# A change to a kernel

A Trainium2 kernel in Tile. Each change is traced through the code before it is run; then its result is given, and at the end why.

## The inputs

From the reference program:

~~~python
D_MODEL = 2048
BATCH = 1
SEQ = 256
DEPTH = 1
SSM_WIDTH = D_MODEL // 2
SSM_GROUP = 16
SSM_GROUPS = SSM_WIDTH // SSM_GROUP
SSM_STATE = 64
DT_MIN = 0.001
DT_MAX = 0.1
ATTN_HEADS = 8
HEAD_DIM = 128
ATTN_WIDTH = ATTN_HEADS * HEAD_DIM
MOBA_BLOCK = 256
MOBA_TOPK = 3
Q_BLOCK = 128
REL_BUCKETS = 32
REL_MAX_DIST = 128
D_FF = 4 * D_MODEL
N_MOD = 6
EPS = 1e-6
NEG_INF = -1e30
IN_WIDTH = SSM_WIDTH + 3 * ATTN_WIDTH + 2 * D_MODEL
kernel_name = "hybrid_s5_moba_gated_block"
_drawn_inputs = setup_inputs
def setup_inputs(seed: int = 0) -> dict:
    key = jax.random.key(seed)
    ks = jax.random.split(key, 24)
    f32 = jnp.float32
    nrm = lambda k, shape, s: jax.random.normal(k, shape, f32) * s
    n_idx = jnp.arange(SSM_STATE, dtype=f32)
    a_re = -0.5 + nrm(ks[4], (DEPTH, SSM_GROUPS, SSM_STATE), 0.01)
    a_im = math.pi * n_idx + nrm(ks[5], (DEPTH, SSM_GROUPS, SSM_STATE), 0.01)
    log_dt = jax.random.uniform(ks[6], (DEPTH, SSM_GROUPS), f32,
                                math.log(DT_MIN), math.log(DT_MAX))
    return {
        "x": nrm(ks[0], (BATCH, SEQ, D_MODEL), 1.0),
        "c": nrm(ks[1], (BATCH, D_MODEL), 1.0),
        "rel_bias": nrm(ks[2], (REL_BUCKETS, ATTN_HEADS), 0.5),
        "w_ada": nrm(ks[3], (DEPTH, D_MODEL, N_MOD * D_MODEL), 0.5 * D_MODEL ** -0.5),
        "b_ada": nrm(ks[7], (DEPTH, N_MOD * D_MODEL), 0.02),
        "norm_mix_g": 1.0 + nrm(ks[8], (DEPTH, D_MODEL), 0.02),
        "w_in": nrm(ks[9], (DEPTH, D_MODEL, IN_WIDTH), D_MODEL ** -0.5),
        "ssm_a_re": a_re,
        "ssm_a_im": a_im,
        "ssm_log_dt": log_dt,
        "ssm_b_re": nrm(ks[10], (DEPTH, SSM_GROUPS, SSM_STATE, SSM_GROUP), (2 * SSM_GROUP) ** -0.5),
        "ssm_b_im": nrm(ks[11], (DEPTH, SSM_GROUPS, SSM_STATE, SSM_GROUP), (2 * SSM_GROUP) ** -0.5),
        "ssm_c_re": nrm(ks[12], (DEPTH, SSM_GROUPS, SSM_GROUP, SSM_STATE), (2 * SSM_STATE) ** -0.5),
        "ssm_c_im": nrm(ks[13], (DEPTH, SSM_GROUPS, SSM_GROUP, SSM_STATE), (2 * SSM_STATE) ** -0.5),
        "ssm_d": nrm(ks[14], (DEPTH, SSM_WIDTH), 1.0),
        "w_glu": nrm(ks[15], (DEPTH, SSM_WIDTH, SSM_WIDTH), SSM_WIDTH ** -0.5),
        "b_glu": nrm(ks[16], (DEPTH, SSM_WIDTH), 0.02),
        "w_proj_ssm": nrm(ks[17], (DEPTH, SSM_WIDTH, D_MODEL), SSM_WIDTH ** -0.5),
        "w_proj_attn": nrm(ks[18], (DEPTH, ATTN_WIDTH, D_MODEL), ATTN_WIDTH ** -0.5),
        "w_out": nrm(ks[19], (DEPTH, D_MODEL, D_MODEL), D_MODEL ** -0.5),
        "norm_mlp_g": 1.0 + nrm(ks[20], (DEPTH, D_MODEL), 0.02),
        "w_ff1": nrm(ks[21], (DEPTH, D_MODEL, D_FF), D_MODEL ** -0.5),
        "w_ff2": nrm(ks[22], (DEPTH, D_FF, D_MODEL), D_FF ** -0.5),
        "norm_final_g": 1.0 + nrm(ks[23], (D_MODEL,), 0.02),
    }
def setup_inputs(seed=0):
    import zlib
    import numpy as np
    out = dict(_drawn_inputs(seed))
    spreads = {}
    factors = {'rel_bias': 3.412,
     'norm_mix_g': 8.0,
     'ssm_a_re': 64.0,
     'ssm_a_im': 64.0,
     'ssm_log_dt': 64.0,
     'ssm_b_re': 64.0,
     'ssm_b_im': 64.0,
     'ssm_c_re': 64.0,
     'ssm_c_im': 64.0,
     'w_glu': 2.732,
     'b_glu': 64.0,
     'norm_mlp_g': 6.184,
     'norm_final_g': 8.323}
    for name, (base, spread) in spreads.items():
        noise = np.random.default_rng([zlib.crc32(name.encode()), seed]).standard_normal(out[name].shape)
        drawn = base * np.exp(spread * noise) if base else spread * noise
        out[name] = __import__('jax').numpy.asarray(drawn.astype(out[name].dtype))
    for name, factor in factors.items():
        out[name] = (out[name] * factor).astype(out[name].dtype)
    return out
~~~

## The kernel

This version passes the check below. Parts that the changes do not touch are left out, as marked.

~~~python
import math
from contextlib import ExitStack
import numpy as np
import concourse.bacc as bacc
import concourse.bass as bass
import concourse.tile as tile
from concourse import mybir
from concourse.bass_utils import run_bass_kernel_spmd as _run
from concourse.masks import make_identity
F32 = mybir.dt.float32
F32R = mybir.dt.float32r
I32 = mybir.dt.int32
AF = mybir.ActivationFunctionType
OP = mybir.AluOpType
AX = mybir.AxisListType
P = 128
S = 256
D = 2048
KT = D // P
DFF = 8192
H = 8
# ... lines 22 to 34 left out
VL = 383
# ... lines 36 to 43 left out
class Kern:
    def __init__(self, ctx, tc, a, out):
# ... lines 46 to 48 left out
        self.big = e(tc.tile_pool(name="big", bufs=1))
        self.wp = e(tc.tile_pool(name="wp", bufs=3))
        self.ps = e(tc.tile_pool(name="ps", bufs=1, space=bass.MemoryType.PSUM))
        self.dr = e(tc.tile_pool(name="dr", bufs=1, space=bass.MemoryType.DRAM))
        self.bg = []
        self.credit = 0.0
        self.rate = 0.0
    def bank(self, name):
        return self.ps.tile([P, 512], F32, name=name, tag="mm", bufs=5)
    def aux(self, name):
        return self.ps.tile([P, 512], F32, name=name, tag="ax", bufs=3)
# ... lines 60 to 66 stand in the diff
    def flush(self):
        while self.bg:
            self.bg.pop(0)()
    def load(self, src, kt, c0):
        w = self.wp.tile([P, 2, 1024], F32, name="wraw", tag="wraw", bufs=3)
        self.nc.sync.dma_start(w, src[kt * P:(kt + 2) * P, c0:c0 + 1024].rearrange("(k p) c -> p k c", p=P))
        return w
    def split(self, hi, lo, src):
        self.nc.scalar.copy(hi, src)
        self.nc.vector.tensor_sub(lo, src, hi.bitcast(F32))
    def stream(self, src, kts, c0):
        for kt in kts[::2]:
            w = self.load(src, kt, c0)
            for k in range(2):
                hi = self.wp.tile([P, 1024], F32R, name="whi", tag="whi", bufs=3)
                lo = self.wp.tile([P, 1024], F32R, name="wlo", tag="wlo", bufs=3)
# ... lines 83 to 94 stand in the diff
                st, sp = i == 0 and blk % 2 == 0, i == n - 1
                nc.tensor.matmul(o, hi[:, c], xh[:, kx, :], start=st, stop=False, skip_group_check=True)
                nc.tensor.matmul(o, hi[:, c], xl[:, kx, :], start=False, stop=False, skip_group_check=True)
                nc.tensor.matmul(o, lo[:, c], xh[:, kx, :], start=False, stop=sp, skip_group_check=True)
        return banks
    def gemm_n(self, src, kts, c0, xh, xl, koff=0):
        nc = self.nc
        banks = [self.bank(f"pn{b}") for b in range(4)]
        n = len(kts)
        for i, (kt, hi, lo) in enumerate(self.stream(src, kts, c0)):
            kx = kt - koff
            for t in range(2):
                tk = slice(t * P, (t + 1) * P)
                for s in range(2):
                    o = banks[t * 2 + s]
                    c = slice(s * 512, (s + 1) * 512)
                    st, sp = i == 0, i == n - 1
                    nc.tensor.matmul(o, xh[:, kx, tk], hi[:, c], start=st, stop=False)
                    nc.tensor.matmul(o, xl[:, kx, tk], hi[:, c], start=False, stop=False)
                    nc.tensor.matmul(o, xh[:, kx, tk], lo[:, c], start=False, stop=sp)
        return banks
    def ada_start(self, col):
        acc = self.big.tile([P, 1024], F32, name="acc", tag="acc", bufs=2)
        self.nc.gpsimd.memset(acc, 0.0)
        self.nc.gpsimd.dma_start(acc[0:1, :], self.a["b_ada"][0:1, col:col + 1024])
        return acc
    def ada_unit(self, acc, col, kt):
        w = self.load(self.w_ada, kt, col)
        for k in range(2):
            self.nc.vector.scalar_tensor_tensor(acc, w[:, k, :], self.cact[:, kt + k:kt + k + 1], acc,
                                                op0=OP.mult, op1=OP.add)
    def ada_cols(self, acc, dst):
        nc = self.nc
        p = self.aux("adac")
        for i in range(8):
            nc.tensor.matmul(p[:, i:i + 1], acc[:, i * P:(i + 1) * P], self.ones[:, 0:1], start=True, stop=True)
        nc.vector.tensor_copy(dst, p[:, 0:8])
    def ada_bcast(self, acc, dst):
        nc = self.nc
        for i in range(2):
            p = self.aux("adab")
            nc.tensor.matmul(p, self.ones, acc[:, i * 512:(i + 1) * 512], start=True, stop=True)
            nc.scalar.copy(dst[:, i * 512:(i + 1) * 512], p)
    def ada_job(self, vec, half, done):
        col = vec * D + half * 1024
        st = {}
        def unit(kt):
            if kt == 0:
                st["acc"] = self.ada_start(col)
            self.ada_unit(st["acc"], col, kt)
            if kt == KT - 2:
                done(st["acc"])
        return [lambda kt=kt: unit(kt) for kt in range(0, KT, 2)]
    def col(self, name, n):
        return self.cp.tile([P, n], F32, name=name, tag=name)
    def consts(self):
        nc, a = self.nc, self.a
        self.ident = self.col("ident", P)
        make_identity(nc, self.ident)
# ... lines 154 to 156 left out
        nc.gpsimd.memset(self.eps, EPS)
        self.mpos = self.col("mpos", 1)
        nc.gpsimd.memset(self.mpos, MAGIC)
        self.mneg = self.col("mneg", 1)
# ... lines 161 to 166 stand in the diff
        r1 = self.big.tile([P, P], F32, name="rows1", tag="SW")
        q = nc.gpsimd
        q.dma_start(r1[0:16, :], a["c"].rearrange("o (r k) -> (o r) k", k=P))
        q.dma_start(r1[16:32, :], a["norm_mix_g"].rearrange("o (r k) -> (o r) k", k=P))
# ... lines 171 to 176 left out
        nc.tensor.transpose(p[:, 0:72], r1[0:72, :], self.ident[0:72, 0:72])
# ... lines 178 to 182 left out
        self.gmlp = self.cols[:, 32:48]
        self.bglu = self.cols[:, 48:56]
        self.d2 = self.cols[:, 56:72]
    def load_x(self):
        x = self.slot("X16", [P, 2, D], name="x")
# ... lines 188 to 190 left out
    def rstd(self, ss, n, name):
# ... lines 192 to 195 left out
        nc.vector.tensor_scalar(v, ss, 1.0 / D, EPS, op0=OP.mult, op1=OP.add)
# ... lines 197 to 200 left out
        nc.vector.tensor_scalar(t, t, -0.5, 1.5, op0=OP.mult, op1=OP.add)
        nc.vector.tensor_mul(s, s, t)
        return s
    def bias_prep(self):
        nc, a = self.nc, self.a
        oh = self.slot("S3", [32, VL], name="oh")
# ... lines 207 to 211 left out
        vec = self.slot("S5", [H, VL], name="bvec")
# ... lines 213 to 216 left out
    def bias_load(self):
        self.tz = self.slot("T", [P, H, S], name="tz")
        s = self.scr
        src = bass.AP(tensor=s.tensor, offset=s.offset + 127, ap=[[VL - 1, P], [P * VL, H], [1, S]])
        self.nc.gpsimd.dma_start(self.tz, src)
    def exp_acc(self, x, name):
# ... lines 223 to 226 left out
        v.tensor_scalar(xc, x, 170.0, -170.0, op0=OP.min, op1=OP.max)
        v.tensor_scalar(nn, xc, LOG2E, MAGIC, op0=OP.mult, op1=OP.add)
        v.tensor_scalar(nn, nn, MAGIC, None, op0=OP.subtract)
        v.scalar_tensor_tensor(r, nn, -LN2H, xc, op0=OP.mult, op1=OP.add)
        v.scalar_tensor_tensor(r, nn, -LN2L, r, op0=OP.mult, op1=OP.add)
        v.tensor_scalar(q, r, 1.0 / 5040, None, op0=OP.mult)
        for k in (720, 120, 24, 6, 2, 1):
            v.scalar_tensor_tensor(q, q, 1.0 / k, r, op0=OP.add, op1=OP.mult)
        v.tensor_scalar(n1, nn, 0.5, MAGIC, op0=OP.mult, op1=OP.add)
# ... lines 236 to 242 left out
    def ssm_params(self):
# ... lines 244 to 253 left out
        nc.tensor.transpose(p[:, 0:96], r2[0:96, :], self.ident[0:96, 0:96])
        par = self.col("par", 96)
        v.tensor_copy(par, p[:, 0:96])
        are, aim, ldt = par[:, 0:32], par[:, 32:64], par[:, 64:96]
        qq, s1, s2, _ = self.exp_acc(ldt, "dt")
        dt = self.col("dt", 32)
        v.scalar_tensor_tensor(dt, qq, 1.0, s1, op0=OP.add, op1=OP.mult)
# ... lines 261 to 267 left out
        v.scalar_tensor_tensor(mag, qq, 1.0, s1, op0=OP.add, op1=OP.mult)
# ... lines 269 to 271 left out
        v.scalar_tensor_tensor(em1, ss, -1.0, em1, op0=OP.add, op1=OP.add)
        n = self.col("tn", 32)
        r = self.col("tr", 32)
        v.tensor_scalar(n, th, INV2PI, MAGIC, op0=OP.mult, op1=OP.add)
        v.tensor_scalar(n, n, MAGIC, None, op0=OP.subtract)
        v.scalar_tensor_tensor(r, n, -PI1, th, op0=OP.mult, op1=OP.add)
        v.scalar_tensor_tensor(r, n, -PI2, r, op0=OP.mult, op1=OP.add)
        v.scalar_tensor_tensor(r, n, -PI3, r, op0=OP.mult, op1=OP.add)
        v.tensor_scalar(r, r, 3.141592, -3.141592, op0=OP.min, op1=OP.max)
        self.g = self.col("g", 32)
        v.tensor_scalar(self.g, r, 2.0 * INV2PI, None, op0=OP.mult)
        v.tensor_scalar(n, self.g, MAGIC, MAGIC, op0=OP.add, op1=OP.subtract)
        v.tensor_sub(self.g, self.g, n)
        sh, sn = self.col("sh", 32), self.col("sn", 32)
        nc.scalar.activation(sh, r, AF.Sin, scale=0.5)
        nc.scalar.activation(sn, r, AF.Sin)
        v.tensor_mul(sh, sh, sh)
        v.scalar_tensor_tensor(sh, sh, -2.0, mag, op0=OP.mult, op1=OP.mult)
        AB = self.col("AB", 128)
        A = AB.rearrange("p (c k j) -> p c k j", c=2, k=2)
        self.Are, self.Aim = A[:, 0], A[:, 1]
        v.tensor_add(A[:, 0, 0], mag, sh)
        v.tensor_mul(A[:, 1, 0], mag, sn)
# ... lines 295 to 301 left out
        v.scalar_tensor_tensor(A[:, 1, 1], A[:, 0, 0], 2.0, A[:, 1, 0], op0=OP.mult, op1=OP.mult)
# ... lines 303 to 315 left out
        v.tensor_mul(t, pre, aim)
        v.tensor_sub(fi, fi, t)
        v.tensor_mul(fi, fi, den)
# ... lines 319 to 350 stand in the diff
            v.tensor_mul(t2, xi, bc(ai))
            v.tensor_sub(orr, t1, t2)
            v.tensor_mul(t1, xi, bc(ar))
            v.tensor_mul(t2, xr, bc(ai))
# ... lines 355 to 361 stand in the diff
            o = slice(h * 16, (h + 1) * 16)
# ... lines 363 to 368 stand in the diff
                p = self.aux("trv")
# ... lines 370 to 380 stand in the diff
        v.tensor_mul(u2, c4(ci), ab4(self.Aim))
# ... lines 382 to 400 stand in the diff
            for k in range(4):
                t = 4 * b + k
# ... lines 403 to 426 stand in the diff
            p = self.aux("trh")
            for k in range(2):
                for t in range(2):
                    nc.tensor.transpose(p[:, k * S + t * P:k * S + (t + 1) * P],
                                        x[:, t, (kt + k) * P:(kt + k + 1) * P], self.ident)
            h = self.big.tile([P, 2, S], F32, name="htmp", tag="htmp", bufs=1)
            for k in range(2):
                nc.scalar.activation(h[:, k, :], p[:, k * S:(k + 1) * S], AF.Identity,
                                     scale=A[:, kt + k:kt + k + 1], bias=B[:, kt + k:kt + k + 1])
            self.split(self.ah[:, kt:kt + 2, :], self.al[:, kt:kt + 2, :], h)
    def attention(self, h):
        nc, v = self.nc, self.nc.vector
        sc = self.asc[:, h % 2]
        s, pT = sc[:, 0:384], sc[:, 384:768]
# ... lines 441 to 443 left out
        nc.tensor.matmul(p[:, 128:384], qT[:, P:S], kT, start=True, stop=True)
        scale = P ** -0.5
        v.scalar_tensor_tensor(s[:, 0:128], p[:, 0:128], scale, self.tz[:, h, 128:256], op0=OP.mult, op1=OP.add)
        v.scalar_tensor_tensor(s[:, 128:384], p[:, 128:384], scale, self.tz[:, h, :], op0=OP.mult, op1=OP.add)
        st = self.cp.tile([P, 6], F32, name="ast", tag="ast", bufs=2)
        v.reduce_max(st[:, 0:1], s[:, 0:128], axis=AX.X, negate=True)
        v.reduce_max(st[:, 1:2], s[:, 128:384], axis=AX.X, negate=True)
# ... lines 451 to 453 left out
        v.tensor_scalar(s[:, 0:128], s[:, 0:128], st[:, 4:5], None, op0=OP.mult)
        v.tensor_scalar(s[:, 128:384], s[:, 128:384], st[:, 5:6], None, op0=OP.mult)
        p2 = self.aux("ptr")
        for i in range(3):
            nc.tensor.transpose(p2[:, i * P:(i + 1) * P], s[:, i * P:(i + 1) * P], self.ident)
        nc.scalar.copy(pT, p2[:, 0:384])
        p3 = self.aux("pav")
        hs = slice(h * P, (h + 1) * P)
        nc.tensor.matmul(p3[:, 0:S], self.v[:, 0, hs], pT[:, 0:S], start=True, stop=True)
        nc.tensor.matmul(p3[:, P:S], self.v[:, 1, hs], pT[:, S:384], start=False, stop=True,
                         skip_group_check=True)
        nc.scalar.copy(self.yatt[:, h, :], p3[:, 0:S])
    def hop_in(self):
        self.U2 = self.slot("S4", [P, 16, P], name="u2")
        for half in range(2):
            for j4 in range(4):
                for s in range(2):
                    b = (j4 % 2) * 64 + s * 32
                    self.nc.gpsimd.dma_start(
                        self.U2[b:b + 32, 8 * half + j4 // 2:8 * half + 8:2, :],
                        self.uT[32 * j4:32 * j4 + 32, 4 * half:4 * half + 4, s, :])
    def hop_out(self):
        self.yT = self.slot("S3", [P, 8, 2, P], name="yT")
        for half in range(2):
            for j4 in range(4):
                for s in range(2):
                    b = (j4 % 2) * 64 + s * 32
                    self.nc.gpsimd.dma_start(
                        self.yT[32 * j4:32 * j4 + 32, 4 * half:4 * half + 4, s, :],
                        self.U2[b:b + 32, 8 * half + j4 // 2:8 * half + 8:2, :])
    def ssm_start(self):
        self.rw = self.slot("SV", [P, 4, 512], name="rw")
        self.ri = self.big.tile([P, 512], F32, name="ri", tag="SW")
        self.tbl = self.slot("T", [P, 2, 2, 512], name="tbl")
        self.nc.vector.memset(self.rw[:, 3].rearrange("p (j c) -> p j c", c=P)[:, :, 0:1], 0.0)
        self.nc.vector.memset(self.ri.rearrange("p (j c) -> p j c", c=P)[:, :, 0:1], 0.0)
    def jset(self, b):
        return [8 * (b // 2) + 2 * k + b % 2 for k in range(4)]
    def ssm_table(self, b):
        nc, v = self.nc, self.nc.vector
        cs, sn = self.tbl[:, b % 2, 0], self.tbl[:, b % 2, 1]
        for jj, j in enumerate(self.jset(b)):
            nc.scalar.activation(cs[:, jj * P:(jj + 1) * P], self.cvec, AF.Identity,
                                 scale=self.g[:, j:j + 1], bias=self.mpos)
        nc.scalar.activation(cs, cs, AF.Identity, bias=self.mneg)
        for jj, j in enumerate(self.jset(b)):
            c = slice(jj * P, (jj + 1) * P)
            v.scalar_tensor_tensor(cs[:, c], self.cvec, self.g[:, j:j + 1], cs[:, c],
                                   op0=OP.mult, op1=OP.subtract)
        nc.scalar.activation(sn, cs, AF.Sin, scale=SIN2PI)
# ... lines 504 to 512 stand in the diff
            t, q = j // 2, slice((j % 2) * 64, (j % 2) * 64 + 64)
# ... lines 514 to 527 stand in the diff
                v.tensor_tensor_scan(w[:, c], self.mag2[:, j:j + 1].to_broadcast([P, P]), w[:, c],
                                     0.0, op0=OP.mult, op1=OP.add)
        f = lambda z: z.rearrange("p (j c) -> p j c", c=P)
        lo = lambda z: f(z)[:, :, 0:P - 1]
        hi = lambda z: f(z)[:, :, 1:P]
        v.tensor_mul(hi(sr), lo(wr), lo(cs))
        v.tensor_mul(lo(t1), lo(wi), lo(sn))
        v.tensor_sub(hi(sr), hi(sr), lo(t1))
        v.tensor_mul(hi(si), lo(wr), lo(sn))
        v.tensor_mul(lo(t1), lo(wi), lo(cs))
        v.tensor_add(hi(si), hi(si), lo(t1))
        p = self.aux("ys")
        q = slice((b % 2) * 64, (b % 2) * 64 + 64)
        t0 = 4 * (b // 2)
        for jj, j in enumerate(js):
            c = slice(jj * P, (jj + 1) * P)
# ... lines 544 to 550 stand in the diff
        for h in range(4):
            y = self.U2[:, 4 * h:4 * h + 4, :].rearrange("p t c -> p (t c)")
            t = self.big.tile([P, 512], F32, name="gt", tag="htmp", bufs=1)
            nc.scalar.activation(t, y, AF.Square, scale=GELU_A)
            v.scalar_tensor_tensor(t, t, 1.0, y, op0=OP.add, op1=OP.mult)
            nc.scalar.activation(t, t, AF.Tanh, scale=GELU_B)
            v.scalar_tensor_tensor(y, t, 1.0, y, op0=OP.add, op1=OP.mult)
    def body(self):
# ... lines 559 to 562 left out
        A1, B1 = self.col("A1", KT), self.col("B1", KT)
        A2, B2 = self.col("A2", KT), self.col("B2", KT)
        g1b = {}
        def fin_scale(A, g, half):
            def f(acc):
                s = slice(half * 8, half * 8 + 8)
                self.ada_cols(acc, A[:, s])
                v.scalar_tensor_tensor(A[:, s], A[:, s], 1.0, g[:, s], op0=OP.add, op1=OP.mult)
            return f
        def fin_shift(B, half):
            return lambda acc: self.ada_cols(acc, B[:, half * 8:half * 8 + 8])
        def pair(i, j):
# ... lines 575 to 585 stand in the diff
        sp = self.col("ssp", 4)
        for t in range(2):
            for i in range(2):
                nc.scalar.activation(jk, x[:, t, i * 1024:(i + 1) * 1024], AF.Square,
                                     accum_out=sp[:, 2 * t + i:2 * t + i + 1])
            v.tensor_add(ss[:, t:t + 1], sp[:, 2 * t:2 * t + 1], sp[:, 2 * t + 1:2 * t + 2])
# ... lines 592 to 602 stand in the diff
        self.make_h(x, range(0, 8), A1, B1)
        self.bg, self.rate = second, 1.0
        self.qk = self.slot("S1", [P, 2, 8, S], name="qk")
        self.v = self.slot("SV", [P, 2, 1024], name="v")
        self.uT = self.slot("S3", [P, 8, 2, P], name="uT")
        def qk_evac(i, banks, add):
            for b in range(4):
                d = self.qk[:, i, 2 * b:2 * b + 2, :]
                src = banks[b].rearrange("p (k s) -> p k s", s=S)
                if add:
                    v.tensor_add(d, d, src)
                else:
                    nc.scalar.copy(d, src)
        def v_evac(banks, add):
            for b in range(4):
                d = self.v[:, b // 2, (b % 2) * 512:(b % 2 + 1) * 512]
                if add:
                    v.tensor_add(d, d, banks[b])
                else:
                    nc.scalar.copy(d, banks[b])
        def u_evac(banks, add):
            for b in range(4):
                for k in range(2):
                    d = self.uT[:, 2 * b + k]
                    src = banks[b][:, k * S:(k + 1) * S].rearrange("p (c s) -> p s c", s=2)
                    if add:
                        v.tensor_add(d, d, src)
                    else:
                        nc.scalar.copy(d, src)
        for g in range(2):
            kts = range(8 * g, 8 * g + 8)
            if g:
# ... lines 635 to 642 stand in the diff
                for h in range(H):
                    self.attention(h)
            u_evac(self.gemm_t(win, kts, 0, self.ah, self.al), g)
        self.hop_in()
        self.ssm_start()
        ga = self.slot("X16", [P, KT, S], name="ga")
        gb = self.slot("S1", [P, KT, S], name="gb")
        tabs = {}
        g1t = {}
        def fin_g1(half):
            def f(acc):
                if half == 0:
                    g1t["t"] = self.slot("S3", [P, D], name="g1b")
# ... lines 656 to 679 stand in the diff
            self.split(yh[:, 2 * k:2 * k + 2], yl[:, 2 * k:2 * k + 2], self.yatt[:, 2 * k:2 * k + 2])
        for cg in range(2):
            banks = self.gemm_t(a["w_proj_attn"][0], range(8), cg * 1024, yh, yl)
            for b in range(4):
                d = gb[:, cg * 8 + 2 * b:cg * 8 + 2 * b + 2, :].rearrange("p k s -> p (k s)")
                nc.scalar.activation(d, d, AF.Sigmoid)
                v.tensor_mul(d, d, banks[b])
        yy = self.slot("VT", [P, 2, 8, S], F32R, name="yy")
# ... lines 688 to 690 left out
        banks = self.gemm_t(a["w_glu"][0], range(8), 0, yy[:, 0], yy[:, 1])
        gg = self.slot("QT", [P, 2, 8, S], F32R, name="gg")
        for b in range(4):
            t = self.big.tile([P, 2, S], F32, name="sg", tag="htmp", bufs=1)
            for k in range(2):
                nc.scalar.activation(t[:, k], banks[b][:, k * S:(k + 1) * S], AF.Sigmoid, scale=0.5,
                                     bias=self.bglu[:, 2 * b + k:2 * b + k + 1])
            s = slice(2 * b, 2 * b + 2)
            v.tensor_mul(t, t, yT[:, s])
            self.split(gg[:, 0, s], gg[:, 1, s], t)
        mh = self.slot("AH", [P, KT, S], F32R, name="mh")
        ml = self.slot("AL", [P, KT, S], F32R, name="ml")
        for cg in range(2):
            banks = self.gemm_t(a["w_proj_ssm"][0], range(8), cg * 1024, gg[:, 0], gg[:, 1])
            for b in range(4):
                s = slice(cg * 8 + 2 * b, cg * 8 + 2 * b + 2)
                d = ga[:, s, :]
                nc.scalar.activation(d, d, AF.Sigmoid)
                for k in range(2):
                    dk = ga[:, cg * 8 + 2 * b + k, :].rearrange("p (c s) -> p s c", s=2)
                    src = banks[b][:, k * S:(k + 1) * S].rearrange("p (s c) -> p s c", s=2)
# ... lines 712 to 718 stand in the diff
            banks = self.gemm_n(a["w_out"][0], range(KT), cg * 1024, mh, ml)
            self.flush()
            for b in range(4):
                t, c = b // 2, slice(cg * 1024 + (b % 2) * 512, cg * 1024 + (b % 2) * 512 + 512)
                tmp = self.big.tile([P, 512], F32, name="xo", tag="SW", bufs=1)
                v.tensor_mul(tmp, banks[b], g1t["t"][:, c])
# ... lines 725 to 728 left out
        v.reduce_sum(ss2, sq.rearrange("p (t c) -> p t c", t=2), axis=AX.X)
        rs2 = self.rstd(ss2, 2, "r2")
        self.ah = self.slot("AH", [P, KT, S], F32R, name="h2h")
        self.al = self.slot("AL", [P, KT, S], F32R, name="h2l")
        xs = self.slot("S1", [P, 2, D], name="xs")
        for c in range(4):
# ... lines 735 to 761 stand in the diff
            for cg in range(2):
                banks = self.gemm_n(w2, range(8 * g, 8 * g + 8), cg * 1024, f[:, 0], f[:, 1], koff=8 * g)
# ... lines 764 to 770 stand in the diff
                        if g == 6:
                            v.tensor_mul(d, d, g2b[:, c])
                            v.tensor_add(x1[:, t, c], x1[:, t, c], d)
                    else:
                        v.tensor_mul(d, banks[b], g2b[:, c])
# ... lines 776 to 785 stand in the diff
        fs = self.col("fs", 2)
        v.reduce_sum(fs, fq.rearrange("p (t c) -> p t c", t=2), axis=AX.X)
        rf = self.rstd(fs, 2, "r3")
        for c in range(4):
            cc = slice(c * 512, (c + 1) * 512)
            for t in range(2):
                v.scalar_tensor_tensor(x1[:, t, cc], x1[:, t, cc], rf[:, t:t + 1], gfb[:, cc],
                                       op0=OP.mult, op1=OP.mult)
# ... lines 794 to 797 left out
def kernel(**inputs):
# ... lines 799 to 806 left out
    out = nc.dram_tensor("out_0_dram", (1, S, D), F32, kind="ExternalOutput").ap()
# ... lines 808 to 811 left out
~~~

## The check

Each version is built for the chip and then run in the instruction-level simulator with its race detector on. The run must end, and the outputs must be finite and agree with the reference within bounds. A version can fail by a data race, a semaphore race, a deadlock, NaN or inf, wrong values, a read of memory that it has not written, or a refusal by the build. The simulator fills memory that was never written with NaN and refuses most reads of bytes that still belong to an earlier tile. Tile gives a tile its slot at its first write; tiles of one tag take their slots in the order in which the code first writes them, while other ready work may be reordered; a deadlock over slots is found when the kernel is built.

## Change 1, to the kernel above

~~~diff
--- before.py
+++ after.py
@@ -60,7 +60,7 @@
     def slot(self, tag, shape, dt=F32, name=None):
         return self.big.tile(shape, dt, name=name or tag, tag=tag, bufs=1)
     def step(self, w=1.0):
-        self.credit += self.rate * w
+        self.credit = min(self.credit + self.rate * w, 3.0)
         while self.bg and self.credit >= 1.0:
             self.credit -= 1.0
             self.bg.pop(0)()
@@ -83,12 +83,15 @@
                 self.split(hi, lo, w[:, k, :])
                 yield kt + k, hi, lo
             self.step()
-    def gemm_t(self, src, kts, c0, xh, xl, koff=0):
+    def gemm_t(self, src, kts, c0, xh, xl, koff=0, mid=None):
         nc = self.nc
         banks = [self.bank(f"pt{b}") for b in range(4)]
         n = len(kts)
         for i, (kt, hi, lo) in enumerate(self.stream(src, kts, c0)):
             kx = kt - koff
+            if mid and i == n // 2:
+                self.flush()
+                mid()
             for blk in range(8):
                 o = banks[blk // 2][:, (blk % 2) * S:(blk % 2 + 1) * S]
                 c = slice(blk * P, (blk + 1) * P)
@@ -161,6 +164,8 @@
         nc.gpsimd.memset(self.mneg, -MAGIC)
         self.hpi = self.col("hpi", 1)
         nc.gpsimd.memset(self.hpi, math.pi / 2)
+        self.hmask = self.col("hmask", 2)
+        nc.vector.reduce_sum(self.hmask, self.ident.rearrange("p (e h c) -> p h e c", h=2, c=16), axis=AX.XY)
         self.cvec = self.col("cvec", P)
         nc.gpsimd.iota(self.cvec, pattern=[[1, P]], base=-64, channel_multiplier=0,
                        allow_small_or_imprecise_dtypes=True)
@@ -319,32 +324,37 @@
         self.fr, self.fi = fr, fi
     def ssm_load(self):
         nc, a = self.nc, self.a
-        bn = self.slot("AH", [32, 2, 2048], name="bnat")
-        cn = self.slot("AL", [32, 2, 2048], name="cnat")
+        nat = self.slot("S4", [P, 2048], name="nat")
         for i, s in enumerate(("re", "im")):
-            nc.gpsimd.dma_start(bn[:, i, :], a["ssm_b_" + s].rearrange("o (j h) n p -> (o j) (h n p)", h=2))
+            q = slice(32 * i, 32 * i + 32)
+            nc.gpsimd.dma_start(nat[q, :], a["ssm_b_" + s].rearrange("o (j h) n p -> (o j) (h n p)", h=2))
+            q = slice(64 + 32 * i, 96 + 32 * i)
             cv = a["ssm_c_" + s].rearrange("o (j h) p n -> (o j) h p n", h=2)
             for h in range(2):
-                nc.gpsimd.dma_start(cn[:, i, :].rearrange("j (p h n) -> j p h n", p=16, h=2)[:, :, h, :], cv[:, h])
-        self.cmp = self.slot("SV", [P, 4, 32, 16], name="cmp")
-        for i in range(2):
-            for w, src in ((0, bn), (1, cn)):
+                nc.gpsimd.dma_start(nat[q, :].rearrange("j (p h n) -> j p h n", p=16, h=2)[:, :, h, :], cv[:, h])
+        self.nat = nat
+    def ssm_compact(self):
+        nc = self.nc
+        nat = self.nat
+        self.cmp = self.slot("S5", [P, 4, 32, 16], name="cmp")
+        for w in range(2):
+            q = slice(64 * w, 64 * w + 64)
+            for g in range(2):
                 p = self.aux("trb")
-                for k in range(16):
-                    if w == 0:
-                        s = src[:, i, :].rearrange("j (m p) -> j m p", p=16)[:, :, k]
-                    else:
-                        s = src[:, i, k * P:(k + 1) * P]
-                    nc.tensor.transpose(p[:, k * 32:(k + 1) * 32], s, self.ident[0:32, 0:32])
-                nc.scalar.copy(self.cmp[:, 2 * w + i], p.rearrange("q (k j) -> q j k", j=32))
-    def ssm_build(self):
+                for k in range(8):
+                    kk = 8 * g + k
+                    s = nat[q, kk::16] if w == 0 else nat[q, kk * P:(kk + 1) * P]
+                    nc.tensor.transpose(p[:, k * 64:(k + 1) * 64], s, self.ident[q, q])
+                nc.scalar.copy(self.cmp[:, 2 * w:2 * w + 2, :, 8 * g:8 * g + 8],
+                               p.rearrange("q (k i j) -> q i j k", i=2, j=32))
+    def ssm_build1(self):
         nc, v = self.nc, self.nc.vector
-        br, bi, cr, ci = [self.cmp[:, i] for i in range(4)]
+        br, bi = self.cmp[:, 0], self.cmp[:, 1]
         w4 = self.slot("S4", [P, 4, 32, 16], name="w4")
         nr, ni, abr, abi = [w4[:, i] for i in range(4)]
-        tt = self.slot("T", [P, 2, 1024], name="tt")
-        t1 = tt[:, 0, 0:512].rearrange("p (j q) -> p j q", q=16)
-        t2 = tt[:, 1, 0:512].rearrange("p (j q) -> p j q", q=16)
+        self.tt = self.slot("T", [P, 2, 1024], name="tt")
+        t1 = self.tt[:, 0, 0:512].rearrange("p (j q) -> p j q", q=16)
+        t2 = self.tt[:, 1, 0:512].rearrange("p (j q) -> p j q", q=16)
         bc = lambda s: s[:, :, None].to_broadcast([P, 32, 16])
         def cmul(orr, oi, ar, ai, xr, xi):
             v.tensor_mul(t1, xr, bc(ar))
@@ -355,7 +365,7 @@
             v.tensor_add(oi, t1, t2)
         cmul(nr, ni, self.fr, self.fi, br, bi)
         cmul(abr, abi, self.Are[:, 0], self.Aim[:, 0], nr, ni)
-        bp = self.slot("S1", [P, 2, 32, 2, 32], name="bp")
+        self.bp = bp = self.slot("QT", [P, 2, 32, 2, 32], name="bp")
         nc.gpsimd.memset(bp, 0.0)
         for h in range(2):
             q = slice(h * 64, (h + 1) * 64)
@@ -363,6 +373,8 @@
             for i, (b0, b1) in enumerate(((abr, nr), (abi, ni))):
                 nc.scalar.copy(bp[q, i, :, 0, o], b0[q])
                 nc.scalar.copy(bp[q, i, :, 1, o], b1[q])
+    def ssm_build2(self):
+        nc = self.nc
         self.VT = self.slot("VT", [P, 2, 16, P], name="vt")
         for i in range(2):
             for b in range(4):
@@ -370,11 +382,14 @@
                 for k in range(4):
                     t = 4 * b + k
                     nc.tensor.transpose(p[:, k * P:(k + 1) * P],
-                                        bp[:, i, 2 * t:2 * t + 2].rearrange("p j s c -> p (j s c)"), self.ident)
+                                        self.bp[:, i, 2 * t:2 * t + 2].rearrange("p j s c -> p (j s c)"), self.ident)
                 nc.scalar.copy(self.VT[:, i, 4 * b:4 * b + 4, :], p.rearrange("q (k n) -> q k n", n=P))
-        ca = self.slot("S3", [P, 2, 32, 2, 16], name="ca")
-        u1 = tt[:, 0].rearrange("p (j k q) -> p j k q", k=2, q=16)
-        u2 = tt[:, 1].rearrange("p (j k q) -> p j k q", k=2, q=16)
+    def ssm_build3(self):
+        nc, v = self.nc, self.nc.vector
+        cr, ci = self.cmp[:, 2], self.cmp[:, 3]
+        self.ca = ca = self.slot("S4", [P, 2, 32, 2, 16], name="ca")
+        u1 = self.tt[:, 0].rearrange("p (j k q) -> p j k q", k=2, q=16)
+        u2 = self.tt[:, 1].rearrange("p (j k q) -> p j k q", k=2, q=16)
         ab4 = lambda s: s.rearrange("p k j -> p j k")[:, :, :, None].to_broadcast([P, 32, 2, 16])
         c4 = lambda s: s[:, :, None, :].to_broadcast([P, 32, 2, 16])
         v.tensor_mul(u1, c4(cr), ab4(self.Are))
@@ -382,19 +397,12 @@
         v.tensor_sub(ca[:, 0], u1, u2)
         v.tensor_mul(u1, c4(cr), ab4(self.Aim))
         v.tensor_mul(u2, c4(ci), ab4(self.Are))
-        v.tensor_add(ca[:, 1], u1, u2)
-        self.QT = self.slot("QT", [P, 2, 32, 2, 32], name="qt")
-        cpad = self.slot("S5", [P, 2, 32, 32], name="cpad")
-        nc.gpsimd.memset(self.QT, 0.0)
-        nc.gpsimd.memset(cpad, 0.0)
-        for h in range(2):
-            q = slice(h * 64, (h + 1) * 64)
-            o = slice(h * 16, (h + 1) * 16)
-            for i in range(2):
-                sc = 1.0 if i == 0 else -1.0
-                nc.scalar.activation(self.QT[q, i, :, :, o], ca[q, i], AF.Copy, scale=sc)
-                nc.scalar.activation(cpad[q, i, :, o], (cr, ci)[i][q], AF.Copy, scale=sc)
-        self.RT = self.slot("RT", [P, 16, 64], name="rt")
+        v.scalar_tensor_tensor(ca[:, 1], u1, -1.0, u2, op0=OP.mult, op1=OP.subtract)
+        nc.scalar.activation(ci, ci, AF.Copy, scale=-1.0)
+    def ssm_build4(self):
+        nc, v = self.nc, self.nc.vector
+        cmp, ca, bp = self.cmp, self.ca, self.bp
+        self.RT = self.slot("RT", [P, 16, 2, 2, 16], name="rt")
         nc.gpsimd.memset(self.RT, 0.0)
         for b in range(4):
             p = self.aux("rk")
@@ -403,24 +411,37 @@
                 for e in range(2):
                     j = 2 * t + e
                     for si in range(2):
-                        pr = slice(e * 64 + si * 32, e * 64 + si * 32 + 32)
+                        m = e * 64 + si * 32
                         for so in range(si, 2):
-                            o = p[pr, k * 64 + so * 32:k * 64 + so * 32 + 32]
+                            o = p[m:m + 32, k * 32 + so * 16:k * 32 + so * 16 + 16]
                             for i in range(2):
-                                rhs = cpad[:, i, j, :] if so == si else self.QT[:, i, j, 0, :]
+                                rhs = cmp[:, 2 + i, j, :] if so == si else ca[:, i, j, 0, :]
                                 nc.tensor.matmul(o, bp[:, i, j, 1, :], rhs, start=i == 0, stop=i == 1,
-                                                 tile_position=(0, e * 64 + si * 32))
-            pv = p[:, 0:256].rearrange("q (k m) -> q k m", m=64)
+                                                 tile_position=(0, m))
+            pv = p[:, 0:128].rearrange("q (k s c) -> q k s c", s=2, c=16)
             for e in range(2):
-                q0 = slice(e * 64, e * 64 + 32)
-                q1 = slice(e * 64 + 32, e * 64 + 64)
-                nc.scalar.copy(self.RT[q0, 4 * b:4 * b + 4, :], pv[q0])
-                nc.scalar.copy(self.RT[q1, 4 * b:4 * b + 4, 32:64], pv[q1, :, 32:64])
+                for si in range(2):
+                    q = slice(e * 64 + si * 32, e * 64 + si * 32 + 32)
+                    for so in range(si, 2):
+                        for h in range(2):
+                            nc.scalar.activation(self.RT[q, 4 * b:4 * b + 4, so, h, :], pv[q, :, so, :], AF.Copy,
+                                                 scale=self.hmask[q, h:h + 1])
+        rt = self.RT.rearrange("p t s h c -> p t (s h c)")
         for t in range(16):
             for e in range(2):
                 q = slice(e * 64, e * 64 + 64)
-                v.scalar_tensor_tensor(self.RT[q, t, :], self.ident[q, q], self.d2[q, t:t + 1], self.RT[q, t, :],
+                v.scalar_tensor_tensor(rt[q, t, :], self.ident[q, q], self.d2[q, t:t + 1], rt[q, t, :],
                                        op0=OP.mult, op1=OP.add)
+        self.rtf = rt
+    def ssm_build5(self):
+        nc = self.nc
+        self.QT = self.slot("QT", [P, 2, 32, 2, 32], name="qt")
+        nc.gpsimd.memset(self.QT, 0.0)
+        for h in range(2):
+            q = slice(h * 64, (h + 1) * 64)
+            o = slice(h * 16, (h + 1) * 16)
+            for i in range(2):
+                nc.scalar.copy(self.QT[q, i, :, :, o], self.ca[q, i])
     def make_h(self, x, kts, A, B):
         nc = self.nc
         for kt in range(kts[0], kts[-1] + 1, 2):
@@ -504,9 +525,11 @@
         nc.scalar.activation(cs, cs, AF.Abs)
         nc.scalar.activation(cs, cs, AF.Sin, scale=-2.0 * math.pi, bias=self.hpi)
         return cs, sn
-    def ssm_batch(self, b, tab):
+    def ssm_in(self, b, tabs):
         nc, v = self.nc, self.nc.vector
-        cs, sn = tab
+        if b + 1 < 8:
+            tabs[b + 1] = self.ssm_table(b + 1)
+        cs, sn = self.cur = tabs.pop(b)
         pr, pi = self.aux("vr"), self.aux("vi")
         js = self.jset(b)
         for jj, j in enumerate(js):
@@ -514,14 +537,19 @@
             c = slice(jj * P, (jj + 1) * P)
             for i, p in ((0, pr), (1, pi)):
                 nc.tensor.matmul(p[:, c], self.VT[q, i, t, :], self.U2[q, t, :], start=True, stop=True)
-        wr, wi, t1, sr = [self.rw[:, i] for i in range(4)]
-        si = self.ri
+        wr, wi, t1 = [self.rw[:, i] for i in range(3)]
         v.tensor_mul(wr, pr, cs)
         v.tensor_mul(t1, pi, sn)
         v.tensor_add(wr, wr, t1)
         v.tensor_mul(wi, pi, cs)
         v.tensor_mul(t1, pr, sn)
         v.tensor_sub(wi, wi, t1)
+    def ssm_out(self, b):
+        nc, v = self.nc, self.nc.vector
+        cs, sn = self.cur
+        js = self.jset(b)
+        wr, wi, t1, sr = [self.rw[:, i] for i in range(4)]
+        si = self.ri
         for w in (wr, wi):
             for jj, j in enumerate(js):
                 c = slice(jj * P, (jj + 1) * P)
@@ -544,7 +572,7 @@
             o = p[q, c]
             nc.tensor.matmul(o, self.QT[:, 0, j].rearrange("p s c -> p (s c)"), sr[:, c], start=True, stop=False)
             nc.tensor.matmul(o, self.QT[:, 1, j].rearrange("p s c -> p (s c)"), si[:, c], start=False, stop=False)
-            nc.tensor.matmul(o, self.RT[q, t0 + jj, :], self.U2[q, t0 + jj, :], start=False, stop=True)
+            nc.tensor.matmul(o, self.rtf[q, t0 + jj, :], self.U2[q, t0 + jj, :], start=False, stop=True)
         nc.scalar.copy(self.U2[q, t0:t0 + 4, :], p[q].rearrange("q (k c) -> q k c", c=P))
     def ssm_gelu(self):
         nc, v = self.nc, self.nc.vector
@@ -575,11 +603,11 @@
             return [f for ab in zip(i, j) for f in ab]
         first = pair(self.ada_job(1, 0, fin_scale(A1, self.gmix, 0)), self.ada_job(0, 0, fin_shift(B1, 0)))
         second = pair(self.ada_job(1, 1, fin_scale(A1, self.gmix, 1)), self.ada_job(0, 1, fin_shift(B1, 1)))
-        first.pop(0)()
-        first.pop(0)()
+        for f in first[:4]:
+            f()
         self.bias_prep()
         self.ssm_load()
-        for f in first[:6]:
+        for f in first[4:10]:
             f()
         ss = self.col("ssx", 2)
         jk = self.slot("RT", [P, 1024], name="junk")
@@ -592,11 +620,8 @@
         rs = self.rstd(ss, 2, "r1")
         for t in range(2):
             nc.scalar.activation(x[:, t, :], x[:, t, :], AF.Copy, scale=rs[:, t:t + 1])
-        self.ssm_params()
-        for f in first[6:]:
+        for f in first[10:]:
             f()
-        self.ssm_build()
-        self.bias_load()
         self.ah = self.slot("AH", [P, KT, S], F32R, name="ah")
         self.al = self.slot("AL", [P, KT, S], F32R, name="al")
         win = a["w_in"][0]
@@ -635,8 +660,19 @@
                 self.flush()
                 self.make_h(x, kts, A1, B1)
             qk_evac(0, self.gemm_t(win, kts, 1024, self.ah, self.al), g)
+            if g == 0:
+                self.ssm_params()
+                self.ssm_compact()
             qk_evac(1, self.gemm_t(win, kts, 2048, self.ah, self.al), g)
+            if g == 0:
+                self.ssm_build1()
+                self.ssm_build2()
             v_evac(self.gemm_n(win, kts, 3072, self.ah, self.al), g)
+            if g == 0:
+                self.ssm_build3()
+                self.ssm_build4()
+                self.ssm_build5()
+                self.bias_load()
             if g:
                 self.asc = self.slot("S4", [P, 2, 768], name="asc")
                 self.yatt = self.slot("S5", [P, 8, S], name="yatt")
@@ -656,24 +692,24 @@
                 self.ada_bcast(acc, g1t["t"][:, half * 1024:(half + 1) * 1024])
             return f
         late = []
-        for half in range(2):
-            late += self.ada_job(4, half, fin_scale(A2, self.gmlp, half))
-            late += self.ada_job(3, half, fin_shift(B2, half))
-        self.bg, self.rate = late, 0.25
+        late += pair(self.ada_job(4, 0, fin_scale(A2, self.gmlp, 0)), self.ada_job(3, 0, fin_shift(B2, 0)))
+        late += self.ada_job(2, 0, fin_g1(0)) + self.ada_job(2, 1, fin_g1(1))
         tabs[0] = self.ssm_table(0)
+        bgl = []
+        for b in range(8):
+            bgl += [lambda b=b: self.ssm_in(b, tabs), lambda b=b: self.ssm_out(b)]
+            bgl += late[2 * b:2 * b + 2]
+        self.bg, self.rate = bgl, 1.0
         for i in range(4):
             dst, c0 = ((ga, 4096), (ga, 5120), (gb, 6144), (gb, 7168))[i]
-            for b in (2 * i, 2 * i + 1):
-                if b + 1 < 8:
-                    tabs[b + 1] = self.ssm_table(b + 1)
-                self.ssm_batch(b, tabs.pop(b))
             banks = self.gemm_t(win, range(KT), c0, self.ah, self.al)
             for b in range(4):
                 nc.scalar.copy(dst[:, (i % 2) * 8 + 2 * b:(i % 2) * 8 + 2 * b + 2, :],
                                banks[b].rearrange("p (k s) -> p k s", s=S))
+        self.flush()
         self.ssm_gelu()
         self.hop_out()
-        self.rate = 0.7
+        self.bg, self.rate = late[16:], 1.0
         yh = self.slot("SV", [P, 8, S], F32R, name="yh")
         yl = self.slot("S4", [P, 8, S], F32R, name="yl")
         for k in range(4):
@@ -712,7 +748,6 @@
                     v.scalar_tensor_tensor(dk, src, 0.5, dk, op0=OP.mult, op1=OP.mult)
                 v.tensor_add(d, d, gb[:, s, :])
                 self.split(mh[:, s], ml[:, s], d)
-        self.bg += self.ada_job(2, 0, fin_g1(0)) + self.ada_job(2, 1, fin_g1(1))
         x1 = self.load_x()
         sq = self.col("sq", 8)
         for cg in range(2):
@@ -735,27 +770,33 @@
             for t in range(2):
                 nc.scalar.activation(xs[:, t, c * 512:(c + 1) * 512], x1[:, t, c * 512:(c + 1) * 512], AF.Copy,
                                      scale=rs2[:, t:t + 1])
-            self.make_h(xs, range(4 * c, 4 * c + 4), A2, B2)
+            if c < 2:
+                self.make_h(xs, range(4 * c, 4 * c + 4), A2, B2)
         g2b = self.slot("S4", [P, D], name="g2b")
         gfb = self.slot("S5", [P, D], name="gfb")
         nc.gpsimd.dma_start(gfb, a["norm_final_g"].rearrange("(o d) -> o d", o=1).to_broadcast([P, D]))
         def fin_g2(half):
             return lambda acc: self.ada_bcast(acc, g2b[:, half * 1024:(half + 1) * 1024])
-        self.bg = self.ada_job(5, 0, fin_g2(0)) + self.ada_job(5, 1, fin_g2(1))
-        self.rate = 0.3
+        late2 = self.ada_job(5, 0, fin_g2(0)) + self.ada_job(5, 1, fin_g2(1))
+        self.bg = pair(self.ada_job(4, 1, fin_scale(A2, self.gmlp, 1)), self.ada_job(3, 1, fin_shift(B2, 1)))
+        self.rate = 2.0
         w1, w2 = a["w_ff1"][0], a["w_ff2"][0]
-        acc = self.slot("S1", [P, 2, D], name="y2")
         ffs = {}
-        def ff1(g):
+        def ff_act(g, banks, part=None):
             f = self.slot(("VT", "QT")[g % 2], [P, 2, 8, S], F32R, name="ff")
             ffs[g] = f
-            banks = self.gemm_t(w1, range(KT), g * 1024, self.ah, self.al)
             for b in range(4):
                 t = self.big.tile([P, 512], F32, name="fr", tag="htmp", bufs=1)
-                nc.scalar.activation(t, banks[b], AF.Relu)
+                if part is None:
+                    nc.scalar.activation(t, banks[b], AF.Relu)
+                else:
+                    v.tensor_add(t, banks[b], part[:, b, :])
+                    nc.scalar.activation(t, t, AF.Relu)
                 nc.scalar.activation(t, t, AF.Square)
                 self.split(f[:, 0, 2 * b:2 * b + 2].rearrange("p k s -> p (k s)"),
                            f[:, 1, 2 * b:2 * b + 2].rearrange("p k s -> p (k s)"), t)
+        def ff1(g):
+            ff_act(g, self.gemm_t(w1, range(KT), g * 1024, self.ah, self.al))
         fq = self.col("fq", 8)
         def ff2(g):
             f = ffs.pop(g)
@@ -764,7 +805,7 @@
                 for b in range(4):
                     t, c = b // 2, slice(cg * 1024 + (b % 2) * 512, cg * 1024 + (b % 2) * 512 + 512)
                     d = acc[:, t, c]
-                    if g == 0:
+                    if g == 1:
                         nc.scalar.copy(d, banks[b])
                     elif g < 7:
                         v.tensor_add(d, d, banks[b])
@@ -776,10 +817,23 @@
                         v.tensor_add(x1[:, t, c], x1[:, t, c], d)
                         nc.scalar.activation(d, x1[:, t, c], AF.Square,
                                              accum_out=fq[:, t * 4 + cg * 2 + b % 2:t * 4 + cg * 2 + b % 2 + 1])
-        ff1(0)
-        for g in range(1, 8):
+        part = self.slot("S3", [P, 4, 512], name="part")
+        banks = self.gemm_t(w1, range(0, 8), 0, self.ah, self.al)
+        for b in range(4):
+            nc.scalar.copy(part[:, b, :], banks[b])
+        def second_half():
+            for c in (2, 3):
+                self.make_h(xs, range(4 * c, 4 * c + 4), A2, B2)
+            self.bg, self.rate = late2, 0.3
+        ff_act(1, self.gemm_t(w1, range(KT), 1024, self.ah, self.al, mid=second_half))
+        ff_act(0, self.gemm_t(w1, range(8, KT), 0, self.ah, self.al), part)
+        acc = self.slot("S1", [P, 2, D], name="y2")
+        ff2(1)
+        ff1(2)
+        ff2(0)
+        for g in range(3, 8):
             ff1(g)
-            if g == 5:
+            if g == 6:
                 self.flush()
             ff2(g - 1)
         ff2(7)
~~~

### Trace

1. The diff, in its order.
 - `step` caps `credit` at 3.0. `gemm_t` gains `mid`, run before the matmuls of trip n//2.
 - `hmask` [128,2] is new.
 - `ssm_load` packs B and C into `nat` (tag S4). `ssm_compact` writes `cmp` (S5).
 - `ssm_build` becomes five parts: `w4` S4, `tt` T, `bp` QT, `ca` S4, `RT` as [P,16,2,2,16], `QT`.
 - `ssm_batch` becomes `ssm_in`/`ssm_out`.
 - In `body`, the SSM setup moves between the g = 0 GEMMs, SSM batches become background jobs, and the g1 jobs start after `hop_out`.
 - The MLP makes half of h2, stores `part` (S3), and calls ff groups in the order 1, 0, then `ff2(1)`, `ff1(2)`, `ff2(0)`.

2. `hmask`: `ident` viewed as (e=4, h=2, c=16), summed over e and c, gives 1 when (p % 32)//16 == h. The `RT` evacuation uses that to keep 16 of 32 columns per row. It is a legal [P,1] scale on ScalarE and is written in `consts`. Closed.

3. `nat`: B rows are (h n p), so `nat[q, kk::16]` has 2048/16 = 128 columns for p = kk. C rows are (p h n), so 128 columns at kk*128. Rows 0..63 hold B re/im and 64..127 hold C. `self.ident[q, q]` starts on the same partition as the data. The PSUM order (k, i, j) with 8*64 = 512 columns matches the rearrange. All 128 rows are loaded. Closed.

4. Is the sign of the C terms kept? The old code scaled the imaginary part by -1 while copying into `QT` and `cpad`. Now `ca[:,1]` = -u1 - u2, and `ci` is negated in place after its last use in `u2`. Both reach the matmuls negative. Closed by those two lines.

5. Slots of the moved setup. S4 goes nat, w4, ca, asc, U2: nat is last read in `ssm_compact`, w4 in `ssm_build1`, ca in `ssm_build5`, each before the next first write. S5 goes bvec, cmp, yatt; cmp ends in `ssm_build4`. QT goes bp then qt, with bp last read in `ssm_build4`. T goes tt, tz, tbl. Sizes are 2048 floats, or 4096 for QT as before. The scratch of `ssm_params` is in lines left out, so its tag is not judged.

6. Batches: `bgl` is in(0), out(0), two late units, in(1), and so on, 32 jobs for 4*8 = 32 steps. `ssm_in(b)` builds table b+1 in `tbl[:, (b+1)%2]`, while `ssm_out(b)` reads `self.cur`, half b%2. The last trip, b = 7, builds no table. The `flush` precedes `ssm_gelu`. Closed.

7. Does `g1b` (S3) meet `yT` (S3)? At `hop_out` two steps' credit is left over, so job 2,0 finishes at step 6 of the attention projection, before the printed `v.tensor_mul(t, t, yT[:, s])`. Its copies must wait for `yT`. Do the readers of `yT` need anything held? Two of three `ax` banks are held, but the w_glu GEMM uses `mm` banks and the free `wraw` slots. Job 2,1 finishes only in `w_proj_ssm`, after those readers. Ready work can pass the waiting copies, so no cycle forms here.

8. Half h2: `gemm_t(w1, range(0, 8), 0, ...)` reads ah 0..7, made for c < 2. In the group 1 call n//2 = 8, so A2/B2 half 1 is finished by the `flush` at the latest, and `second_half` fills ah 8..15 before the matmul with kx = 8. `ff_act(0, ...)` adds `part[:, b, :]`, with one PSUM input. Group 1 initialises `acc` through `if g == 1`, and `y2` (S1) is first written after xs was last read. Closed.

9. Tags of the ff tiles: `f = self.slot(("VT", "QT")[g % 2], ...)`, each with bufs=1.
 - Group 1 takes QT and group 0 takes VT.
 - `ff2(1)` consumes QT.
 - `ff1(2)` then asks for VT, since 2 % 2 = 0.
 - Only after it does `ff2(0)` pop and read group 0's tile, also VT.
 So group 2's first write comes in the code before group 0's last reads. Can reordering save it, as in step 7?

10. What `ff1(2)` holds. Its `gemm_t` takes four of the five `mm` banks, pt0..pt3. For b = 0, Relu copies pt0 into `fr` (tag htmp, bufs=1), then `split` must write f2 in VT. That waits for f0 to be released. `fr` of b = 0 is still to be read by `split`, so `fr` of b = 1 gets no slot, and pt1, pt2, pt3 stay full. Only pt0's bank comes back: 5 - 3 = 2 banks are free.

11. What `ff2(0)` needs. `gemm_n` writes four banks pn0..pn3 at the first kt: t = 0 uses pn0 and pn1, t = 1 uses pn2 and pn3. Two banks serve pn0 and pn1. The first matmul into pn2 needs a third, held by pt1. Could pn0 and pn1 finish first and be evacuated? Each spans 8 kt, while `whi`/`wlo` have 3 slots each and every hi/lo is also read by the pn2 and pn3 matmuls. After three kt the stream has no slot, so pn0 never reaches its stop. Nor can pn banks be allotted before pt banks, because the first writes of tag `mm` keep code order.

12. The cycle: f2's write needs f0 released; f0 needs the matmuls into pn2/pn3; those need pt1's bank; pt1 needs `fr` b = 1; that needs `split` of b = 0, which is f2's write. No printed line breaks it. The old order 0, 1, `ff2(0)`, 2 always freed VT first.

13. Remaining places: from g = 3, `ff1(3)` takes QT after `ff2(1)`, and `ff2(2)` follows, so parity would hold. The flush at g == 6 precedes `ff2(6)`, which reads `g2b`. These are sound.

14. Weighing: step 7 is an inverted order with enough spare slots; steps 9 to 12 are an inverted order whose readers need the banks held by the blocked writer. This cycle does not depend on timing and is found when slots are assigned. The forecast is a slot deadlock at build.

Verdict before the run: it deadlocks (chance of passing: 4 in 100).

### Result

The version deadlocked.

~~~text
DeadlockException: Deadlock detected!
Tile fr_9300 (needed by I-9301, InstActivation from kernel.py::791) is waiting for a slot of tag 'htmp' of pool 'big' (bufs=1); all of that tag's slots are held by fr_9295.
Tile ff_9294 (needed by I-9298, InstTensorCopy from kernel.py::75) is waiting for a slot of tag 'VT' of pool 'big' (bufs=1); all of that tag's slots are held by ff_8486.
Tile whi_9371 (needed by I-9373, InstTensorCopy from kernel.py::75) is waiting for a slot of tag 'whi' (without tag= or offset=, a tile's tag is its name) of pool 'wp' (bufs=3); all of that tag's slots are held by whi_9321, whi_9337, whi_9355.
Tile pn2_9317 (needed by I-9331, InstMatmult from kernel.py::115) is waiting for a slot of tag 'mm' of pool 'ps' (bufs=5); all of that tag's slots are held by pn0_9315, pn1_9316, pt1_8809, pt2_8810, pt3_8811.
Tile wraw_9470 (needed by I-9471, InstDMACopy from kernel.py::72) is waiting for a slot of tag 'wraw' (without tag= or offset=, a tile's tag is its name) of pool 'wp' (bufs=3); all of that tag's slots are held by wraw_9353, wraw_9387, wraw_9428.
If the tiles on a line above must be live at the same time, raise bufs= for their tag or give some of them another tag.
  line 862, in kernel: with tile.TileContext(nc) as tc, ExitStack() as ctx:
~~~

## Trying a fix

Steps 9 to 12 found it: the message's `ff_9294` is group 2's tile, waiting for `VT` held by group 0's `ff_8486`; `fr_9300`, `pn2_9317` and `whi_9371` close the cycle. `ff2(0)` must precede `ff1(2)`, which needs no further slot or bank.

~~~diff
--- before.py
+++ after.py
@@ -830,6 +830,6 @@
         acc = self.slot("S1", [P, 2, D], name="y2")
         ff2(1)
+        ff2(0)
         ff1(2)
-        ff2(0)
         for g in range(3, 8):
             ff1(g)
~~~

`ff2(0)` now reads group 0's tile before `ff1(2)` asks for `VT`. `ff2(1)` still initialises `acc`, and `ff2(0)` adds to it. From g = 3 on, each tag's previous group is read before its next tile is written, and the flush at g = 6 still precedes `g2b`'s use. No space is added. The risk left is a numerical error or race in the SSM rewrite that the build failure hid, since this version has never run. Chance of passing: 88 in 100.

The patched version passed the check.

The run confirms that the cycle is gone and that the values agree; the patched version was not run on a chip. The patch cures the fault. It gives up `ff1(2)` standing between `ff2(1)` and `ff2(0)`. The cause's "`ff2(0)` must precede `ff1(2)`" is too strong: with that order kept, the tag choice `("VT", "QT")[g % 2]` could instead put group 1 in VT and group 0 in QT, with the tags of groups 2 to 7 unchanged.

## Why change 1 failed

The description of the check gives the rule: tiles of one tag are first written in code order. With `bufs=1` the next tile also waits for the earlier one's last reader. The kernel before the change called `ff2(g - 1)` before `ff1(g + 1)`, the next user of the same tag, so every group was read before its slot was asked for again. Change 1 broke that for `VT` alone, and the patched order restores it there; on `QT`, `ff2(1)` came before `ff1(3)` in both versions.

On a chip. The build stops while the instructions are being ordered, so no program exists and nothing reaches a chip.

The trace in hindsight. The forecast was right. Step 9 decided it, by setting group 2's VT write before group 0's last reads. Steps 10 to 12 then showed that reordering could not help.

Recounted and holding: 5 - 3 = 2 free banks; 32 jobs against 32 steps; with the credit cap reached beforehand, job 2,0 ends at step 6 of the attention projection. Step 5 left the scratch of `ssm_params` open as unprinted. The patched version keeps that placement and passes, which settles it for this check, together with the inverted S3 order of step 7. The pass also settles for this check the numerical error or race in the SSM rewrite that the try's forecast left open.

To carry over. When a change reorders producer and consumer calls whose tiles share the slots of a tag, list per tag the order of first writes and last reads. Where a first write comes in the code before the reads that must free its slot, count the banks and slots that the blocked writer keeps from those readers.
